# A change to a kernel

A Trainium2 kernel in Tile for eight cores. Each change is traced through the code before it is run; then its result is given, and at the end why.

## The inputs

From the reference program:

~~~python
D_MODEL = 2048
BATCH = 1
SEQ = 256
DEPTH = 1
GRID_W = 64
CTX_LEN = 256
LRU_WIDTH = D_MODEL // 2
LRU_HEADS = 8
LRU_HEAD_DIM = LRU_WIDTH // LRU_HEADS
LRU_C = 8.0
CONV_W = 4
CONV_LEFT = 2
SGU_WIDTH = D_MODEL // 2
SGU_GROUPS = 8
SGU_GROUP_DIM = SGU_WIDTH // SGU_GROUPS
CHUNK = 128
ROWS_PER_CHUNK = CHUNK // GRID_W
MIX_WIDTH = LRU_WIDTH + SGU_WIDTH
IN_WIDTH = 2 * LRU_WIDTH + 2 * SGU_WIDTH
PEER_HEADS = 8
PEER_NKEYS = 128
PEER_EXPERTS = PEER_NKEYS * PEER_NKEYS
PEER_QDIM = 256
PEER_HALF = PEER_QDIM // 2
PEER_TOPK = 16
PEER_BLOCK = 128
N_MOD = 6
EPS = 1e-6
kernel_name = "hybrid_rglru_sgu_peer_prefix_dit"
_drawn_inputs = setup_float32
def setup_float32(seed: int = 0) -> dict:
    key = jax.random.key(0)
    ks = jax.random.split(key, 32)
    f32 = jnp.float32
    D = D_MODEL
    def nrm(k, shape, scale):
        return jax.random.normal(k, shape, f32) * scale
    u_a = jax.random.uniform(ks[14], (DEPTH, 2, LRU_WIDTH), f32, 0.9, 0.999)
    s_a = u_a ** (1.0 / LRU_C)
    lru_lambda = jnp.log(s_a) - jnp.log1p(-s_a)
    return {
        "x": nrm(ks[0], (BATCH, SEQ, D), 1.0),
        "c": nrm(ks[1], (BATCH, D), 1.0),
        "ctx": nrm(ks[2], (BATCH, CTX_LEN, D), 1.0),
        "c_ctx": nrm(ks[3], (D,), 1.0),
        "w_mod": nrm(ks[4], (DEPTH, D, N_MOD * D), D ** -0.5),
        "b_mod": nrm(ks[5], (DEPTH, N_MOD * D), 0.02),
        "norm1_g": 1.0 + nrm(ks[6], (DEPTH, D), 0.02),
        "norm2_g": 1.0 + nrm(ks[7], (DEPTH, D), 0.02),
        "w_in": nrm(ks[8], (DEPTH, D, IN_WIDTH), D ** -0.5),
        "conv_w": nrm(ks[9], (DEPTH, CONV_W, LRU_WIDTH), CONV_W ** -0.5),
        "conv_b": nrm(ks[10], (DEPTH, LRU_WIDTH), 0.02),
        "lru_wa": nrm(ks[11], (DEPTH, 2, LRU_HEADS, LRU_HEAD_DIM, LRU_HEAD_DIM), LRU_HEAD_DIM ** -0.5),
        "lru_ba": nrm(ks[12], (DEPTH, 2, LRU_WIDTH), 0.02),
        "lru_wx": nrm(ks[13], (DEPTH, 2, LRU_HEADS, LRU_HEAD_DIM, LRU_HEAD_DIM), LRU_HEAD_DIM ** -0.5),
        "lru_bx": nrm(ks[15], (DEPTH, 2, LRU_WIDTH), 0.02),
        "lru_lambda": lru_lambda,
        "sgu_w": nrm(ks[16], (DEPTH, SGU_GROUPS, CHUNK, CHUNK), CHUNK ** -0.5),
        "sgu_b": nrm(ks[17], (DEPTH, SGU_GROUPS, CHUNK), 0.02),
        "w_out": nrm(ks[18], (DEPTH, MIX_WIDTH, D), MIX_WIDTH ** -0.5),
        "peer_wq": nrm(ks[19], (DEPTH, D, PEER_HEADS * PEER_QDIM), D ** -0.5),
        "peer_k1": nrm(ks[20], (DEPTH, PEER_HEADS, PEER_NKEYS, PEER_HALF), PEER_HALF ** -0.5),
        "peer_k2": nrm(ks[21], (DEPTH, PEER_HEADS, PEER_NKEYS, PEER_HALF), PEER_HALF ** -0.5),
        "peer_u": nrm(ks[22], (DEPTH, PEER_EXPERTS, D), D ** -0.5),
        "peer_v": nrm(ks[23], (DEPTH, PEER_EXPERTS, D), PEER_HEADS ** -0.5),
        "final_g": 1.0 + nrm(ks[24], (D,), 0.02),
    }
def setup_float32(seed=0):
    import zlib
    import numpy as np
    out = dict(_drawn_inputs(seed))
    spreads = {}
    factors = {'norm1_g': 2.949,
     'norm2_g': 6.639,
     'lru_ba': 8.0,
     'lru_bx': 8.0,
     'sgu_b': 8.0,
     'final_g': 2.917}
    for name, (base, spread) in spreads.items():
        noise = np.random.default_rng([zlib.crc32(name.encode()), seed]).standard_normal(out[name].shape)
        drawn = base * np.exp(spread * noise) if base else spread * noise
        out[name] = __import__('jax').numpy.asarray(drawn.astype(out[name].dtype))
    for name, factor in factors.items():
        out[name] = (out[name] * factor).astype(out[name].dtype)
    return out
def setup_inputs():
    return {k: jnp.asarray(v).astype(jnp.bfloat16) for k, v in setup_float32(0).items()}
~~~

## The kernel

This version passes the check below.

~~~python
import math
from concourse import bass, mybir
from concourse.masks import make_identity
AX = ("core_a", "core_b", "hbm")
BF = mybir.dt.bfloat16
F32 = mybir.dt.float32
U32 = mybir.dt.uint32
A = mybir.AluOpType
AF = mybir.ActivationFunctionType
GROUPS = [list(range(8))]
K = 1024
LN_EXP = "natural_log_exp_and_others"
GELU = "gelu_apprx_tanh_and_others"
EXP_TANH = "exp_and_others"
ET = mybir.EngineType
def input_shard_spec():
    return {
        "x": (None, None, AX),
        "ctx": (None, None, AX),
        "w_in": (None, AX, None),
        "norm1_g": (None, AX),
        "norm2_g": (None, AX),
        "final_g": (AX,),
        "conv_w": (None, None, AX),
        "conv_b": (None, AX),
        "lru_wa": (None, None, AX, None, None),
        "lru_ba": (None, None, AX),
        "lru_wx": (None, None, AX, None, None),
        "lru_bx": (None, None, AX),
        "lru_lambda": (None, None, AX),
        "sgu_w": (None, AX, None, None),
        "sgu_b": (None, AX, None),
        "w_out": (None, None, AX),
        "peer_wq": (None, None, AX),
        "peer_k1": (None, AX, None, None),
        "peer_k2": (None, AX, None, None),
        "peer_u": (None, AX, None),
        "peer_v": (None, AX, None),
    }
def kernel(tc, ins, outs):
    nc = tc.nc
    with (
        tc.sbuf_pool(name="big", bufs=1) as big,
        tc.sbuf_pool(name="small", bufs=1) as sm,
        tc.psum_pool(name="ps", bufs=1) as ps,
        tc.manual_schedule(engines={ET.PE, ET.Activation, ET.DVE, ET.SP}),
    ):
        body(tc, nc, ins, outs, big, sm, ps)
def body(tc, nc, ins, outs, big, sm, ps):
    V, S, T, G = nc.vector, nc.scalar, nc.tensor, nc.gpsimd
    act = S.activation
    sync = mybir.DependencyInfo(mybir.DependencyClass.Sync, mybir.DependencyReason.DATA)
    use_table = S.preload_act_table_set
    bulk = []
    limit = [1572864]
    def load(out, in_, size=262144):
        i = nc.sync.dma_start(out=out, in_=in_)
        total, n = size, len(bulk)
        while n and total <= limit[0]:
            n -= 1
            total += bulk[n][1]
        if total > limit[0]:
            tc.add_manual_dep(i.ins, bulk[n][0].ins.name, sync, reason="bounded queue")
        bulk.append((i, size))
        return i
    def small(out, in_):
        nc.sync.dma_start(out=out, in_=in_)
    nstream = [0]
    def gather(dst, src, pattern, form="repeat", **kw):
        nstream[0] += 1
        with tc.collective(replica_groups=GROUPS, shared_outs=[dst], sems=1, stream=f"s{nstream[0]}") as cc:
            (recv,) = cc.sems
            inc = cc.remote_dma_broadcast_einops(dst, src, remote_sem=recv, **{form: pattern}, **kw)
            cc.wait_inc(recv, inc, acquire=[dst])
    A2A = "R p S f -> S p R f"
    AG = "R p f -> S p R f"
    ZG = "R (i b) f -> S (R i) b f"
    def at(name, shape, dt, off):
        return big.tile(shape, dt, name=name, offset=int(off * K))
    def mm(name, shape=(128, 512), dt=F32):
        return ps.tile(list(shape), dt, name=name, tag="mm", bufs=4)
    def psm(name, shape, dt=F32):
        return ps.tile(list(shape), dt, name=name, tag="sm", bufs=2)
    def ptr(name, shape, dt=BF):
        return ps.tile(list(shape), dt, name=name, tag="tr", bufs=2)
    flip = [0]
    last = [None]
    def evac(dst, src, eng=None):
        flip[0] ^= 1
        if eng is None:
            eng = "AV"[flip[0]]
        last[0] = {"V": V.tensor_copy, "A": S.copy, "P": G.tensor_copy}[eng](dst, src)
        return last[0]
    def hold(i, after):
        tc.add_manual_dep(i.ins, after.ins.name, sync, reason="after the exchange")
    cc_t = sm.tile([128, 2, 16], BF, name="cc_t")
    S.dma_start(out=cc_t[:, 0, :], in_=ins["c"][0].rearrange("(p k) -> p k", k=16))
    S.dma_start(out=cc_t[:, 1, :], in_=ins["c_ctx"].rearrange("(p k) -> p k", k=16))
    xin = at("xin", [128, 2, 2, 256], BF, 40)
    nc.sync.dma_start(out=xin[:, 0], in_=ins["ctx"][0].rearrange("(a p) d -> p a d", p=128))
    S.dma_start(out=xin[:, 1], in_=ins["x"][0].rearrange("(a p) d -> p a d", p=128))
    ng = sm.tile([128, 3, 2], BF, name="ng")
    vr2 = sm.tile([11, 128], BF, name="vr2")
    two = lambda a: a.rearrange("(p h) -> p h", h=2)
    S.dma_start(out=ng[:, 0, :], in_=two(ins["norm1_g"][0]))
    wi = at("wi", [128, 2, 4096], BF, 80)
    wsrc = ins["w_in"][0].rearrange("(p h) n -> p h n", p=128)
    def load_wi(s, hs=(0, 1)):
        for h in hs:
            load(wi[:, h, 1024 * s:1024 * s + 1024], wsrc[:, h, 1024 * s:1024 * s + 1024])
    pid = nc.sync.partition_id()
    wmod = ins["w_mod"][0].rearrange("(p k) n -> p k n", k=16)
    def load_wm(j, off, n=4, after=None):
        t = at(f"wm{j}", [128, 16, 256], BF, off)
        m = 16 // n
        for h in range(n):
            i = load(t[:, m * h:m * h + m, :], wmod[:, m * h:m * h + m, bass.ds(pid * 256 + j * 2048, 256)], 1048576 // n)
            if after is not None and h == 0:
                hold(i, after)
        return t
    bm = sm.tile([1, 6, 256], BF, name="bm")
    wm = {0: load_wm(0, 64, 2)}
    small(bm[:], ins["b_mod"].rearrange("o (j n) -> o j n", j=6)[:, :, bass.ds(pid * 256, 256)])
    wm[1] = load_wm(1, 72)
    limit[0] = 1048576
    load_wi(0)
    load_wi(3)
    wg = at("wg", [128, 4, 128], BF, 48)
    small(wg[:, 0:2, :], ins["lru_wa"][0, :, 0].rearrange("d i j -> i d j"))
    small(wg[:, 2:4, :], ins["lru_wx"][0, :, 0].rearrange("d i j -> i d j"))
    load_wi(1)
    load_wi(2)
    idn = sm.tile([128, 128], BF, name="idn")
    make_identity(nc, idn[:])
    idf = sm.tile([128, 128], F32, name="idf")
    make_identity(nc, idf[:])
    eps = sm.tile([128, 2], F32, name="eps")
    V.memset(eps[:, 0:1], 1e-6)
    V.memset(eps[:, 1:2], -math.log(2.0))
    mhalf = sm.tile([128, 2], F32, name="mhalf")
    V.memset(mhalf[:], -0.5)
    ones256 = at("ones256", [128, 256], BF, 63)
    V.memset(ones256[:], 1.0)
    onef = sm.tile([128, 1], F32, name="onef")
    V.memset(onef[:], 1.0)
    ones = sm.tile([128, 128], BF, name="ones")
    V.memset(ones[:], 1.0)
    brow = sm.tile([1, 4], BF, name="brow")
    V.memset(brow[:], 0.0)
    V.memset(brow[:, 0:1], 1.0)
    V.memset(brow[:, 2:3], 1.0)
    io128 = sm.tile([128, 128], BF, name="io128")
    G.iota(io128[:], [[1, 128]], base=0, channel_multiplier=0, allow_small_or_imprecise_dtypes=True)
    io16 = sm.tile([128, 16], BF, name="io16")
    G.iota(io16[:], [[1, 16]], base=0, channel_multiplier=0, allow_small_or_imprecise_dtypes=True)
    use_table(LN_EXP)
    cf = sm.tile([128, 32], F32, name="cf")
    V.tensor_scalar(cf[:], cc_t[:].rearrange("p a k -> p (a k)"), -80.0, None, A.max)
    ce = sm.tile([128, 32], F32, name="ce")
    act(ce[:], cf[:], AF.Exp, scale=-1.0)
    V.tensor_scalar(ce[:], ce[:], 1.0, None, A.add)
    V.reciprocal(ce[:], ce[:])
    V.tensor_tensor(cf[:], ce[:], cc_t[:].rearrange("p a k -> p (a k)"), A.mult)
    smat = sm.tile([128, 16, 2, 2], BF, name="smat")
    cfv = cf[:].rearrange("p (a k) -> p k a", a=2)
    V.tensor_copy(smat[:, :, :, 0], cfv)
    V.tensor_tensor(smat[:, :, :, 1], cfv, smat[:, :, :, 0], A.subtract)
    xsq = at("xsq", [128, 256], BF, 47)
    sx = sm.tile([128, 4], F32, name="sx")
    for i in range(4):
        act(xsq[:], xin[:, i // 2, i % 2], AF.Square, accum_out=sx[:, i:i + 1])
    sxg = sm.tile([128, 8, 4], F32, name="sxg")
    gather(sxg[:], sx[:], AG)
    r0 = 0
    for name, n in (("conv_w", 4), ("conv_b", 1), ("lru_ba", 2), ("lru_bx", 2), ("lru_lambda", 2)):
        src = ins[name][0]
        G.dma_start(out=vr2[r0:r0 + n, :], in_=src.unsqueeze(0) if name == "conv_b" else src)
        r0 += n
    tx = psm("tx", [128, 2, 256], BF)
    for a in range(2):
        for h in range(2):
            T.transpose(tx[:, h, 128 * a:128 * a + 128], xin[:, 1, a, h:256:2], idn[:])
    xT = at("xT", [128, 2, 256], BF, 46)
    V.tensor_copy(xT[:], tx[:])
    vt = sm.tile([128, 17], F32, name="vt")
    V.tensor_copy(vt[:, 0:2], ng[:, 0, :])
    md = sm.tile([128, 6, 2, 2], F32, name="md")
    pmod = {}
    def mod_mm(j, ks=range(16)):
        first, last_ = j != 4 and j != 3, j != 2 and j != 4
        if ks[0] == 0:
            if j < 2:
                pmod[j] = psm(f"pmod{j}", [128, 2, 4])[:]
            elif j == 2:
                pmod["all"] = ptr("pmod", (128, 3, 2, 4), F32)
            if j >= 2:
                pmod[j] = pmod["all"][:, j - 2]
            for h in range(2):
                T.matmul(pmod[j][:, h, :], bm[:, j, h:256:2], brow[:], start=h == 0 and first, stop=False)
        for k in ks:
            for h in range(2):
                T.matmul(pmod[j][:, h, :], wm[j][:, k, h:256:2],
                         smat[:, k].rearrange("p a b -> p (a b)"), start=False, stop=k == 15 and h == 1 and last_)
    def mod_red(j):
        V.tensor_reduce(md[:, j], pmod[j].rearrange("p h (s b) -> p h s b", b=2), mybir.AxisListType.X, A.add)
    def mod(j):
        mod_mm(j)
        mod_red(j)
    def warm_up(n, src=None, pool=mm):
        w = pool("warm", [128, 256])
        for _ in range(n):
            T.matmul(w[:], idn[:], ones256[:] if src is None else src, start=True, stop=True)
    mod_mm(0)
    mod_mm(1, range(8))
    warm_up(3)
    rx = sm.tile([128, 4], F32, name="rx")
    V.tensor_reduce(rx[:], sxg[:].rearrange("p r f -> p f r"), mybir.AxisListType.X, A.add)
    mod_red(0)
    act(rx[:], rx[:], AF.Ln, scale=1.0 / 2048, bias=eps[:, 0:1])
    act(rx[:], rx[:], AF.Exp, scale=-0.5)
    xn = at("xn", [128, 2, 2, 256], BF, 42)
    tpx = ptr("tpx", [128, 2, 512])
    for i in range(4):
        V.tensor_scalar(xn[:, i // 2, i % 2], xin[:, i // 2, i % 2], rx[:, i:i + 1], None, A.mult)
        for h in range(2):
            T.transpose(tpx[:, h, 128 * i:128 * i + 128], xn[:, i // 2, i % 2, h:256:2], idn[:])
    N1, CW, CB, BA, LAM, N2, FG = 0, 2, 6, 7, 11, 13, 15
    mod_mm(1, range(8, 16))
    mod_red(1)
    warm_up(3)
    pmm = sm.tile([128, 2, 2], F32, name="pmm")
    for h in range(2):
        V.tensor_scalar(pmm[:, h, :], md[:, 1, h, :], 1.0, vt[:, N1 + h:N1 + h + 1], A.add, A.mult)
    hn = at("hn", [128, 2, 512], BF, 44)
    for s in range(2):
        m = 1 - s
        act(hn[:, 0, 256 * s:256 * s + 256], tpx[:, 0, 256 * s:256 * s + 256], AF.Identity, scale=pmm[:, 0, m:m + 1],
            bias=md[:, 0, 0, m:m + 1])
        V.tensor_scalar(hn[:, 1, 256 * s:256 * s + 256], tpx[:, 1, 256 * s:256 * s + 256], pmm[:, 1, m:m + 1],
                        md[:, 0, 1, m:m + 1], A.mult, A.add)
    def proj(name, sec, s, off, eng=None):
        snd = at(f"{name}s", [128, 8, 256], BF, off)
        rcv = at(f"{name}r", [128, 8, 256], BF, off + 20)
        for q in range(4):
            p = mm(f"{name}p", (128, 2, 256))
            for i in range(2):
                c0 = 1024 * sec + 128 * (2 * q + i)
                for h in range(2):
                    T.matmul(p[:, i], wi[:, h, c0:c0 + 128], hn[:, h, 256 * s:256 * s + 256], start=h == 0, stop=h == 1)
            evac(snd[:, 2 * q:2 * q + 2, :], p[:], eng)
        gather(rcv[:], snd[:], A2A, form="rearrange")
        return rcv
    def reduce8(out, rcv):
        for r in range(8):
            T.matmul(out, idn[:], rcv[:, r, :], start=r == 0, stop=r == 7)
    vsn = at("vsn", [128, 8, 256], BF, 16)
    rv_ = at("rv", [128, 8, 256], BF, 36)
    def proj_v(n):
        for q in range(2):
            p = mm("vp", (128, 4, 128))
            for h in range(2):
                T.matmul(p[:].rearrange("p a b -> p (a b)"), hn[:, h, 256 + 128 * n:384 + 128 * n],
                         wi[:, h, 3072 + 512 * q:3584 + 512 * q], start=h == 0, stop=h == 1)
            evac(vsn[:, 4 * q:4 * q + 4, 128 * n:128 * n + 128], p[:], "VA"[n])
    rxc = proj("xc", 0, 0, 0)
    rxl = proj("xl", 0, 1, 4)
    small(ng[:, 1, :], two(ins["norm2_g"][0]))
    small(ng[:, 2, :], two(ins["final_g"]))
    wm[2] = load_wm(2, 152, after=last[0])
    kk = at("kk", [128, 3, 128], BF, 49)
    small(kk[:, 0, :], ins["peer_k1"][0, 0])
    small(kk[:, 1, :], ins["peer_k2"][0, 0])
    small(kk[:, 2, :], ins["sgu_w"][0, 0])
    bs = sm.tile([1, 128], BF, name="bs")
    small(bs[:], ins["sgu_b"][0])
    wm[4] = load_wm(4, 169)
    wm[3] = load_wm(3, 161)
    tv2 = psm("tv2", [128, 11], BF)
    T.transpose(tv2[:], vr2[:], idn[0:11, 0:11])
    V.tensor_copy(vt[:, 2:13], tv2[:])
    spa = sm.tile([128, 2], F32, name="spa")
    spb = sm.tile([128, 2], F32, name="spb")
    act(spa[:], vt[:, LAM:LAM + 2], AF.Abs)
    act(spa[:], spa[:], AF.Exp, scale=-1.0)
    act(spa[:], spa[:], AF.Ln, bias=1.0)
    use_table(GELU)
    kt = sm.tile([128, 3, 128], BF, name="kt")
    xc = at("xc", [128, 2, 256], F32, 96)
    xcb = at("xcb", [128, 2, 256], BF, 98)
    th = at("th", [128, 4, 2, 256], F32, 100)
    av = at("av", [128, 2, 2, 256], F32, 112)
    sq = at("sq", [128, 2, 2, 256], F32, 116)
    bv = at("bv", [128, 2, 2, 256], F32, 120)
    hh = at("hh", [128, 2, 2, 256], F32, 124)
    gg = at("gg", [128, 256], F32, 99)
    gv = at("gv", [128, 2, 128], F32, 108)
    gu = at("gu", [128, 256], F32, 109)
    def conv(s, rcv):
        px = mm(f"px{s}", (128, 256))
        reduce8(px[:], rcv)
        o = xc[:, s]
        act(o, px[:], AF.Identity, scale=vt[:, CW + 2:CW + 3], bias=vt[:, CB:CB + 1])
        for kk_, sh in ((0, -2), (1, -1), (3, 1)):
            a0, a1 = max(0, -sh), 256 - max(0, sh)
            V.scalar_tensor_tensor(o[:, a0:a1], px[:, a0 + sh:a1 + sh], vt[:, CW + kk_:CW + kk_ + 1], o[:, a0:a1],
                                   A.mult, A.add)
        V.tensor_copy(xcb[:, s], o)
    def tanhs(s):
        for i in range(2):
            p = mm(f"gate{s}{i}", (128, 2, 256))
            for d in range(2):
                T.matmul(p[:, d], wg[:, 2 * i + d, :], xcb[:, s], start=True, stop=True)
            for d in range(2):
                act(th[:, 2 * i + d, s], p[:, d], AF.Tanh, scale=0.5, bias=hba[:, 2 * i + d:2 * i + d + 1])
    def inputs(s):
        x = xc[:, s].unsqueeze(1).broadcast_to((128, 2, 256))
        G.tensor_tensor(bv[:, :, s], th[:, 2:4, s], x, A.mult)
        G.tensor_tensor(bv[:, :, s], bv[:, :, s], x, A.add)
    st = sm.tile([128, 2, 6], F32, name="st")
    mv = sm.tile([128, 2, 2], F32, name="mv")
    rs = sm.tile([128, 2], F32, name="rs")
    pmix = psm("pmix", [128, 2, 128])
    proj_v(0)
    hba = sm.tile([128, 4], F32, name="hba")
    V.tensor_scalar(hba[:], vt[:, BA:BA + 4], 0.5, None, A.mult)
    V.tensor_scalar(spb[:], vt[:, LAM:LAM + 2], -1.0, 0.0, A.mult, A.max)
    V.tensor_tensor(spa[:], spa[:], spb[:], A.add)
    V.tensor_scalar(spa[:], spa[:], -4.0, None, A.mult)
    gsn = at("gsn", [128, 8, 256], BF, 8)
    rg_ = at("gr", [128, 8, 256], BF, 28)
    usn = at("usn", [128, 8, 256], BF, 12)
    ru_ = at("ru", [128, 8, 256], BF, 32)
    def part(name, sec, q):
        p = mm(name, (128, 2, 256))
        for i in range(2):
            c0 = 1024 * sec + 128 * (2 * q + i)
            for h in range(2):
                T.matmul(p[:, i], wi[:, h, c0:c0 + 128], hn[:, h, 256:512], start=h == 0, stop=h == 1)
        return p
    def g_part(q):
        p = part("gp", 1, q)
        evac(gsn[:, 2 * q:2 * q + 2, :], p[:], "V")
    conv(0, rxc)
    proj_v(1)
    gather(rv_[:], vsn[:], A2A, form="rearrange")
    conv(1, rxl)
    tanhs(0)
    inputs(0)
    g_part(0)
    g_part(1)
    tanhs(1)
    inputs(1)
    pv = ptr("pv", (128, 256), F32)
    reduce8(pv[:], rv_)
    act(gv[:].rearrange("p a b -> p (a b)"), pv[:], AF.Gelu_apprx_tanh)
    g_part(2)
    for n in range(2):
        V.bn_stats(st[:, n, :], gv[:, n, :])
        V.bn_aggr(mv[:, n, :], st[:, n, :])
    V.tensor_scalar(rs[:], mv[:, :, 1], 1e-6, None, A.add)
    G.tensor_tensor(rs[:], rs[:], mhalf[:], A.pow)
    g_part(3)
    gather(rg_[:], gsn[:], A2A, form="rearrange")
    tk = psm("tk", [128, 3, 128], BF)
    for i in range(3):
        T.transpose(tk[:, i, :], kk[:, i, :], idn[:])
    up = [part("up", 2, q) for q in range(4)]
    u_evac = lambda q, eng: evac(usn[:, 2 * q:2 * q + 2, :], up[q][:], eng)
    use_table(LN_EXP)
    fl = lambda a: a.rearrange("p s t -> p (s t)")
    for d in range(2):
        act(fl(av[:, d]), fl(th[:, d]), AF.Exp, scale=spa[:, d:d + 1], bias=spa[:, d:d + 1])
    for d in range(2):
        V.scalar_tensor_tensor(fl(sq[:, d]), fl(av[:, d]), 0.99999994, fl(av[:, d]), A.min, A.mult)
    u_evac(0, "A")
    for d in range(2):
        act(fl(sq[:, d]), fl(sq[:, d]), AF.Ln, scale=-1.0, bias=1.0)
        act(fl(sq[:, d]), fl(sq[:, d]), AF.Exp, scale=0.5, bias=eps[:, 1:2])
        if d == 0:
            u_sent = u_evac(1, "A")
    def drive(d, s, e=G):
        e.tensor_tensor(bv[:, d, s], bv[:, d, s], sq[:, d, s], A.mult)
    def scan(d, s):
        r = slice(None, None, -1) if d else slice(None)
        init = 0.0 if s == 0 else (hh[:, 1, 0, 0:1] if d else hh[:, 0, 0, 255:256])
        V.tensor_tensor_scan(hh[:, d, s, r], av[:, d, s, r], bv[:, d, s, r], init, A.mult, A.add)
    u_evac(2, "V")
    u_evac(3, "V")
    drive(0, 1)
    gather(ru_[:], usn[:], A2A, form="rearrange")
    drive(1, 1)
    drive(0, 0, V)
    scan(0, 0)
    scan(0, 1)
    wo = at("wo", [128, 16, 256], BF, 185)
    wos = ins["w_out"][0].rearrange("(k p) n -> p k n", p=128)
    for h in range(3):
        i = load(wo[:, 4 * h:4 * h + 4], wos[:, 4 * h:4 * h + 4])
        if h == 0:
            hold(i, u_sent)
    vn = at("vn", [128, 2, 128], BF, 111)
    mod_mm(2)
    mod_mm(4)
    mod_mm(3, range(8))
    S.copy(kt[:], tk[:])
    use_table(GELU)
    for n in range(2):
        V.tensor_scalar(vn[:, n, :], gv[:, n, :], mv[:, n, 0:1], rs[:, n:n + 1], A.subtract, A.mult)
    pg = mm("pg", (128, 256))
    reduce8(pg[:], rg_)
    act(gg[:], pg[:], AF.Gelu_apprx_tanh)
    warm_up(1)
    mod_mm(3, range(8, 16))
    for n in range(2):
        T.matmul(pmix[:, n, :], vn[:, n, :], kt[:, 2, :], start=True, stop=False)
        T.matmul(pmix[:, n, :], ones[0:1, :], bs[:], start=False, stop=True)
    pu = mm("pu", (128, 256))
    reduce8(pu[:], ru_)
    act(gu[:], pu[:], AF.Gelu_apprx_tanh)
    use_table(LN_EXP)
    drive(1, 0, V)
    scan(1, 0)
    scan(1, 1)
    yl = sm.tile([128, 256], BF, name="yl")
    ysum = at("ysum", [128, 256], F32, 110)
    V.tensor_tensor(ysum[:], hh[:, 0, 1], hh[:, 1, 1], A.add)
    V.tensor_tensor(yl[:], ysum[:], gg[:], A.mult)
    yla = at("yla", [128, 8, 256], BF, 68)
    gather(yla[:], yl[:], AG)
    warm_up(10)
    ysg = sm.tile([128, 256], BF, name="ysg")
    ys_ready = V.tensor_tensor(ysg[:], gu[:], pmix[:].rearrange("p a b -> p (a b)"), A.mult)
    V.tensor_copy(vt[:, 13:17], ng[:, 1:3, :].rearrange("p a h -> p (a h)"))
    ysa = at("ysa", [128, 8, 256], BF, 64)
    gather(ysa[:], ysg[:], AG)
    us = ins["peer_u"][0].rearrange("(p k) n -> p k n", p=128)
    vs = ins["peer_v"][0].rearrange("(p k) n -> p k n", p=128)
    ust = {}
    utk = {}
    ON_PE = (0, 1)
    def u_half(k, after=None):
        h = k % 2
        if h == 0:
            ust[k // 2] = at(f"ust{k // 2}", [128, 2, 2048], BF, 128 + 8 * (k // 2 % 3))
        t = ust[k // 2]
        if k not in ON_PE:
            for a in range(4):
                src = us[:, k, 512 * a:512 * a + 512].rearrange("(g j) c -> j g c", g=4)
                load(t[32 * a:32 * a + 32, h].rearrange("j (g c) -> j g c", g=4), src, 131072)
            return
        for g in range(2):
            c = slice(1024 * g, 1024 * g + 1024)
            i = load(t[:, h, c], us[:, k, c])
            if after is not None:
                tc.add_manual_dep(i.ins, after.ins.name, sync, reason="after the exchange")
    def u_load(k2):
        for h in range(2):
            u_half(2 * k2 + h)
    vt_ = [None] * 16
    def v_load(c, after=None):
        t = at(f"v{c}", [128, 2, 2048], BF, 64 + 8 * c)
        for h in range(2):
            for g in range(2):
                i = load(t[:, h, 1024 * g:1024 * g + 1024], vs[:, 2 * c + h, 1024 * g:1024 * g + 1024])
                if after is not None and (h, g) == (1, 0):
                    hold(i, after)
            vt_[2 * c + h] = t[:, h]
    def u_tr(k, engines, pool=ptr):
        utk[k] = at(f"ut{k}", [128, 16, 128], BF, 4 * k)
        src = ust[k // 2][:, k % 2]
        for g in range(2):
            tp = pool("tpu", [128, 8, 128], BF)
            for j in range(8):
                T.transpose(tp[:, j, :], src[:, 8 * g + j:2048:16], idn[:])
            (V.tensor_copy if engines[g] == "V" else S.copy)(utk[k][:, 8 * g:8 * g + 8, :], tp[:])
    def u_dve(k, parts=1):
        utk[k] = at(f"ut{k}", [128, 8, 128], F32, 4 * k)
        src = ust[k // 2][:].bitcast(F32)[:, k % 2].rearrange("p (g i b) -> p g b i", g=4, b=8)
        dst = utk[k][:].rearrange("p b (g j) -> p g b j", g=4)
        m = 8 // parts
        for q in range(parts):
            V.transpose(dst[:, :, m * q:m * q + m], src[:, :, m * q:m * q + m])
    def u(k):
        if k not in ON_PE:
            u_dve(k)
    def u_cols(k, j):
        if k in ON_PE:
            return utk[k][:, j, :]
        return utk[k][:].bitcast(BF)[:, j // 2, j % 2:256:2]
    wq = at("wq", [128, 16, 256], BF, 177)
    wqs = ins["peer_wq"][0].rearrange("(p b) n -> p b n", b=16)
    hold(load(wo[:, 12:16], wos[:, 12:16]), ys_ready)
    for h in range(4):
        load(wq[:, 4 * h:4 * h + 4], wqs[:, 4 * h:4 * h + 4])
    V.tensor_reduce(md[:, 2:5], pmod["all"][:].rearrange("p j h (s b) -> p j h s b", b=2), mybir.AxisListType.X, A.add)
    a2v = sm.tile([128, 2], F32, name="a2v")
    for h in range(2):
        V.tensor_scalar(a2v[:, h:h + 1], md[:, 4, h, 0:1], 1.0, vt[:, N2 + h:N2 + h + 1], A.add, A.mult)
    x1 = sm.tile([128, 2, 256], F32, name="x1")
    zmf = [at(f"zm{h}", [128, 130], F32, 106 + h) for h in range(2)]
    zgf = [at(f"zg{h}", [128, 8, 130], F32, 152 + 4.0625 * h) for h in range(2)]
    zm = [z[:].bitcast(BF) for z in zmf]
    x1q = at("x1q", [128, 2, 256], BF, 118)
    po = [mm(f"po{h}", (128, 256)) for h in range(2)]
    for k in range(8):
        for h in range(2):
            T.matmul(po[h][:], wo[:, k, h:256:2], yla[:, k, :], start=k == 0, stop=False)
    for h in range(2):
        V.tensor_copy(zm[h][:, 256:257], md[:, 3, h, 0:1])
        V.memset(zm[h][:, 257:258], 0.0)
    V.memset(zmf[0][:, 129:130], 0.0)
    V.memset(zmf[1][:, 129:130], 0.0)
    pss = psm("pss", [128, 1])
    psq = psm("psq", [128, 1])
    for h in range(2):
        for k in range(8):
            T.matmul(po[h][:], wo[:, 8 + k, h:256:2], ysa[:, k, :], start=False, stop=k == 7)
        V.scalar_tensor_tensor(x1[:, h, :], po[h][:], md[:, 2, h, 0:1], xT[:, h, :], A.mult, A.add)
        V.tensor_scalar(zm[h][:, 0:256], x1[:, h, :], a2v[:, h:h + 1], None, A.mult)
        gather(zgf[h][:], zmf[h][:], ZG, sizes={"i": 16})
        act(x1q[:, h, :], x1[:, h, :], AF.Square)
    warm_up(6)
    for t in range(2):
        p1 = (pss, psq)[t]
        for h in range(2):
            T.matmul(p1[:], x1q[:, h, 128 * t:128 * t + 128], ones[:, 0:1], start=h == 0, stop=h == 1)
    ssl = sm.tile([128, 2], F32, name="ssl")
    V.tensor_copy(ssl[:, 0:1], pss[:])
    z_sent = V.tensor_copy(ssl[:, 1:2], psq[:])
    ssg = sm.tile([128, 8, 2], F32, name="ssg")
    gather(ssg[:], ssl[:], AG)
    zg = [z[:].bitcast(BF) for z in zgf]
    warm_up(12)
    u_half(0, z_sent)
    u_half(1)
    u_load(1)
    qT = at("qT", [128, 2, 256], BF, 104)
    qf = at("qf", [128, 2, 256], F32, 112)
    qb = sm.tile([128, 2], F32, name="qb")
    zr = lambda b: zg[b % 2][:, b // 2, 0:257]
    korder = list(range(0, 16, 2)) + list(range(1, 16, 2))
    pq = [mm(f"pq{i}", (128, 257)) for i in range(2)]
    for i in range(2):
        for k in korder:
            T.matmul(pq[i][:], wq[:, k, 128 * i:128 * i + 128], zr(k), start=k == 0, stop=k == 15)
        if i:
            break
        ssr = sm.tile([128, 2], F32, name="ssr")
        V.tensor_reduce(ssr[:], ssg[:].rearrange("p r f -> p f r"), mybir.AxisListType.X, A.add)
        prs = psm("prs", [128, 256])
        for t in range(2):
            ssb = at(f"ssb{t}", [128, 128], F32, 116 + t / 2)
            V.tensor_copy(ssb[:], ssr[:, t:t + 1].broadcast_to((128, 128)))
            T.matmul(prs[:, 128 * t:128 * t + 128], ssb[:], idf[:], start=True, stop=True)
        rstd = sm.tile([128, 256], F32, name="rstd")
        act(rstd[:], prs[:], AF.Ln, scale=1.0 / 2048, bias=eps[:, 0:1])
        act(rstd[:], rstd[:], AF.Exp, scale=-0.5)
    zn = at("zn", [128, 2, 8, 257], BF, 176.5)
    for b in range(2):
        G.tensor_copy(zn[:, b, :, 256:257], zg[b][:, :, 256:257])
        for g in range(2):
            r = slice(4 * g, 4 * g + 4)
            G.tensor_tensor(zn[:, b, r, 0:256], zg[b][:, r, 0:256], rstd[:].unsqueeze(1).broadcast_to((128, 4, 256)),
                            A.mult)
    for i in range(2):
        p = pq[i]
        V.tensor_copy(qb[:, i:i + 1], p[:, 256:257])
        V.tensor_tensor(qf[:, i, :], p[:, 0:256], rstd[:], A.mult)
        V.tensor_scalar(qT[:, i, :], qf[:, i, :], qb[:, i:i + 1], None, A.add)
    v16 = sm.tile([128, 2, 2, 16], F32, name="v16")
    i16 = sm.tile([128, 2, 2, 16], U32, name="i16")
    c16 = sm.tile([128, 2, 16], F32, name="c16")
    f16 = sm.tile([128, 2, 16], U32, name="f16")
    psc = []
    u_tr(0, "AA")
    limit[0] = 1048576
    u_load(2)
    for t in range(2):
        p = psm(f"psc{t}", (128, 2, 128))
        for i in range(2):
            T.matmul(p[:, i, :], qT[:, i, 128 * t:128 * t + 128], kt[:, i, :], start=True, stop=True)
        psc.append(p)
    u_tr(1, "AA", mm)
    steps = []
    def do(fn, *a, **kw):
        steps.append(lambda: fn(*a, **kw))
    def top16(*groups):
        for a in (0, 8):
            for val, idx, src, tmp in groups:
                do(V.max, val[:, a:a + 8], tmp if a else src)
            for val, idx, src, tmp in groups:
                do(V.max_index, idx[:, a:a + 8], val[:, a:a + 8], tmp if a else src)
            for val, idx, src, tmp in groups:
                if not a:
                    do(V.match_replace, tmp, val[:, 0:8], src, -3.0e38)
    sct = [at(f"sct{t}", [128, 2, 128], F32, 160.5 + t) for t in range(2)]
    cand = [at(f"cand{t}", [128, 16, 16], F32, 162.5 + t) for t in range(2)]
    ctmp = [at(f"ctmp{t}", [128, 256], F32, 164.5 + t) for t in range(2)]
    eqs = [at(f"eq{i}", [128, 32, 16], BF, 166.5 + i) for i in range(2)]
    for t in range(2):
        top16(*((v16[:, t, i], i16[:, t, i], psc[t][:, i, :], sct[t][:, i]) for i in range(2)))
    for t in range(2):
        do(V.tensor_tensor, cand[t][:], v16[:, t, 0].unsqueeze(2).broadcast_to((128, 16, 16)),
           v16[:, t, 1].unsqueeze(1).broadcast_to((128, 16, 16)), A.add)
    top16(*((c16[:, t], f16[:, t], cand[t][:].rearrange("p a b -> p (a b)"), ctmp[t][:]) for t in range(2)))
    ge = sm.tile([128, 2, 16], F32, name="ge")
    gs = sm.tile([128, 2], F32, name="gs")
    do(V.tensor_tensor, ge[:], c16[:], c16[:, :, 0:1].broadcast_to((128, 2, 16)), A.subtract)
    for t in range(2):
        do(act, ge[:, t], ge[:, t], AF.Exp, accum_out=gs[:, t:t + 1])
    do(use_table, GELU)
    n_softmax = len(steps)
    rt = sm.tile([128, 2, 3, 16], BF, name="rt")
    i16f = sm.tile([128, 2, 2, 16], BF, name="i16f")
    do(G.tensor_copy, i16f[:].rearrange("p i t a -> p t i a"), i16[:])
    ab = sm.tile([128, 2, 2, 16], U32, name="ab")
    do(V.tensor_scalar, ab[:, 0], f16[:], 4, None, A.logical_shift_right)
    do(V.tensor_scalar, ab[:, 1], f16[:], 15, None, A.bitwise_and)
    abf = sm.tile([128, 64, 2], BF, name="abf")
    do(V.tensor_copy, abf[:], ab[:].rearrange("p i t j -> p (i t j)").unsqueeze(2).broadcast_to((128, 64, 2)))
    esel = sm.tile([128, 2, 2, 16], U32, name="esel")
    eself = sm.tile([128, 32], F32, name="eself")[:]
    b4 = (128, 32, 8, 2)
    io4 = io16[:].rearrange("p (a b) -> p a b", b=2).unsqueeze(1).broadcast_to(b4)
    def select(i, e):
        eq = eqs[i]
        e4 = eq[:].rearrange("p (t j) a -> p t j a", j=16)
        pick = i16f[:, i].unsqueeze(2).broadcast_to((128, 2, 16, 16))
        do(V.tensor_tensor, eq[:].rearrange("p g (a b) -> p g a b", b=2), io4,
           abf[:, 32 * i:32 * i + 32].unsqueeze(2).broadcast_to(b4), A.is_equal)
        do(e.tensor_tensor, e4, e4, pick, A.mult)
        for n in (8, 4, 2):
            do(e.tensor_tensor, eq[:, :, 0:n], eq[:, :, 0:n], eq[:, :, n:2 * n], A.add)
        total = eself if e is G else esel[:, i].rearrange("p t j -> p (t j)")
        do(e.tensor_tensor, total.unsqueeze(2), eq[:, :, 0:1], eq[:, :, 1:2], A.add)
        if e is G:
            do(G.tensor_copy, esel[:, i].rearrange("p t j -> p (t j)"), total)
    select(1, G)
    n_pool = len(steps)
    do(V.reciprocal, gs[:], gs[:])
    do(V.tensor_tensor, rt[:, :, 2, :], ge[:], gs[:].unsqueeze(2).broadcast_to((128, 2, 16)), A.mult)
    select(0, V)
    eu = sm.tile([128, 4, 2, 16], U32, name="eu")
    do(V.tensor_scalar, eu[:, 0], esel[:, 0], 112, None, A.bitwise_and)
    do(V.tensor_scalar, eu[:, 1], esel[:, 0], 15, 3, A.bitwise_and, A.logical_shift_left)
    do(V.tensor_scalar, eu[:, 2], esel[:, 1], 15, None, A.bitwise_and)
    do(V.tensor_scalar, eu[:, 3], esel[:, 1], 4, None, A.logical_shift_right)
    for j in range(2):
        do(V.tensor_tensor, rt[:, :, j, :], eu[:, j], eu[:, 2 + j], A.add)
    actb = at("actb", [128, 16, 256], BF, 168.5)
    ub = sm.tile([128, 16], F32, name="ub")
    gsend = [at(f"gsend{h}", [128, 8, 16, 16], BF, 120 + 4 * h) for h in range(2)]
    grecv = [at(f"grecv{h}", [128, 8, 16, 16], BF, (185, 16.25)[h]) for h in range(2)]
    rgd = sm.tile([128, 3, 64], BF, name="rgd")
    iob = io128[:].rearrange("p (a b) -> p a b", b=2).unsqueeze(1).broadcast_to((128, 8, 64, 2))
    oh = {}
    def route():
        prt = psm("prt", [16, 3, 256], BF)
        for t in range(2):
            for j in range(3):
                T.transpose(prt[:, j, 128 * t:128 * t + 128], rt[:, t, j, :], idn[:])
        rts = at("rts", [16, 3, 512], BF, 112)
        S.copy(rts[:].rearrange("s j (t b) -> s (j t) b", b=2),
               prt[:].rearrange("s j t -> s (j t)").unsqueeze(2).broadcast_to((16, 768, 2)))
        gather(rgd[:], rts[:], "R s j (S t) -> S (R s) j t", form="rearrange")
    def onehot(c):
        sl = lambda j: rgd[:, j, 16 * c:16 * c + 16].rearrange("p (t b) -> p t b", b=2).unsqueeze(2).broadcast_to((128, 8, 64, 2))
        off = (160.5, 164.5, 152, 156)[c]
        ohb = at(f"ohb{c}", [128, 8, 64, 2], BF, off)
        oha = at(f"oha{c}", [128, 8, 64, 2], BF, off + 2)
        oh[c] = (ohb, oha)
        parts = [
            lambda: V.tensor_tensor(oha[:], iob, sl(0), A.is_equal),
            lambda: (G if c % 2 else V).tensor_tensor(oha[:], oha[:], sl(2), A.mult),
            lambda: V.tensor_tensor(ohb[:], iob, sl(1), A.is_equal),
        ]
        return parts
    def gates(c, engines=(S, S)):
        ohb, oha = oh[c]
        for g in range(2):
            p = mm(f"pG{c}{g}", (128, 4, 128))
            for t in range(4):
                T.matmul(p[:, t, :], ohb[:, 4 * g + t].rearrange("p a b -> p (a b)"),
                         oha[:, 4 * g + t].rearrange("p a b -> p (a b)"), start=True, stop=True)
            t0 = 8 * (c % 2) + 4 * g
            i = (V.tensor_copy if engines[g] is V else S.copy)(gsend[c // 2][:].rearrange("p c k t -> p t (c k)")[:, t0:t0 + 4, :], p[:])
        return i
    def send_gates(h):
        gather(grecv[h][:].rearrange("p r k t -> p r (k t)"), gsend[h][:].rearrange("p c k t -> p c (k t)"),
               "R p S f -> S p R f", form="rearrange")
    N_RAW = 3
    N_EV = 5
    raw = at("raw", [128, N_RAW, 256], F32, 112)
    def gelu(k):
        src = actb[:, k, :] if k < N_EV else pact[k][:, 0:256]
        if k >= N_EV:
            S.copy(ub[:, k:k + 1], pact[k][:, 256:257])
        act(actb[:, k, :], src, AF.Gelu_apprx_tanh, bias=ub[:, k:k + 1])
    def gate(k):
        for h in range(2):
            a = actb[:, k, :].rearrange("p (r h t) -> p h r t", r=8, h=2)[:, h]
            V.tensor_tensor(a, a, grecv[h][:, :, k, :], A.mult)
    n_gelu = n_gate = 0
    vq = list(range(8))
    pact = {}
    def evac_act(k):
        S.copy(ub[:, k:k + 1], pact[k][:, 256:257])
        if k < N_RAW:
            S.copy(raw[:, k], pact[k][:, 0:256])
            G.tensor_tensor(actb[:, k, :], raw[:, k], rstd[:], A.mult)
        else:
            S.copy(actb[:, k, :], pact[k][:, 0:256])
    def step(n):
        for _ in range(min(n, len(steps))):
            steps.pop(0)()
    for k in range(16):
        if k == 0:
            step(10)
            u(2)
            step(5)
            u(3)
            step(5)
            u_load(3)
            u_load(4)
            v_load(vq.pop(0))
        p = pact[k] = mm("pact", (128, 257)) if k < 12 or k == 14 else psm("pact", (128, 257))
        for n, j in enumerate(korder if k < 4 else range(16)):
            T.matmul(p[:], u_cols(k, j), zr(j) if k < N_RAW else zn[:, j % 2, j // 2], start=n == 0, stop=n == 15)
            if k == 13 and n == 7:
                gates(2)
                gates_sent = gates(3, (S, V))
        if k == 8:
            route()
            v_load(vq.pop(0))
            u(10)
            u(11)
            u(12)
            ohs = [onehot(c) for c in range(4)]
            for c, n in ((1, 0), (1, 1), (3, 0), (3, 1), (0, 0), (0, 1), (0, 2), (1, 2)):
                ohs[c][n]()
            u(13)
            for c, n in ((2, 0), (2, 1), (2, 2), (3, 2)):
                ohs[c][n]()
            u(14)
        if k + 2 in ON_PE:
            u_tr(k + 2, "AA")
        if 1 <= k <= N_EV:
            evac_act(k - 1)
        if k == 2:
            step(2)
            u(4)
            step(6)
            u(5)
            u_load(5)
            step(4)
        if k == 4:
            u(6)
            step(n_pool - 32)
            u(7)
            u_load(6)
            u(8)
            step(100)
            u_dve(9, 2)
            u_load(7)
            v_load(vq.pop(0))
        if k >= 5:
            while n_gelu < k:
                gelu(n_gelu)
                n_gelu += 1
        if k == 12:
            for c in (0, 1):
                gates(c)
            send_gates(0)
        if k == 13:
            send_gates(1)
            u(15)
        if k >= 14:
            while n_gate < n_gelu - 1:
                gate(n_gate)
                n_gate += 1
    gelu(15)
    while n_gate < 16:
        gate(n_gate)
        n_gate += 1
    for c in vq:
        v_load(c, gates_sent if c == vq[0] else None)
    wm[5] = load_wm(5, 128)
    use_table(LN_EXP)
    ops = [at("op0", [128, 8, 2, 128], BF, 24)]
    rgs = [at("rg0", [128, 8, 2, 128], BF, 8.25)]
    flat = lambda a: a[:].rearrange("p s h t -> p s (h t)")
    vcol = lambda k, j: vt_[k][:, 256 * (j // 2) + j % 2:256 * (j // 2) + 256:2]
    def first_half():
        acc = [mm(f"acc{q}", (128, 4, 128)) for q in range(4)]
        for k in range(16):
            for j in range(16):
                T.matmul(acc[j // 4][:, j % 4], vcol(k, j), actb[:, k, 0:128], start=k == 0 and j % 4 == 0,
                         stop=k == 15 and j % 4 == 3)
        mod5(range(8))
        for q in range(4):
            evac(ops[0][:, 2 * q:2 * q + 2].rearrange("p s h t -> p (s h t)"), acc[q][:].rearrange("p a t -> p (a t)"))
        gather(flat(rgs[0]), flat(ops[0]), A2A, form="rearrange")
        mod5(range(8, 16))
    m5 = at("m5acc", [128, 256], F32, 57)
    def mod5(ks):
        for k in ks:
            if k == 0:
                V.tensor_scalar(m5[:], wm[5][:, 0], cf[:, 0:1], None, A.mult)
            else:
                V.scalar_tensor_tensor(m5[:], wm[5][:, k], cf[:, k:k + 1], m5[:], A.mult, A.add)
    def mod5_sum(acc):
        p = ptr("pmod5", (128, 2, 1), F32)
        for h in range(2):
            T.matmul(p[:, h], acc[:, h:256:2], onef[:], start=True, stop=False)
            T.matmul(p[:, h], bm[:, 5, h:256:2], brow[:, 0:1], start=False, stop=True)
        V.tensor_copy(md[:, 5, :, 0:1], p[:])
    op1 = [at(f"op1{h}", [128, 8, 128], BF, 28 + 2 * h) for h in range(2)]
    rg1 = [at(f"rg1{h}", [128, 8, 128], BF, 12.25 + 2 * h) for h in range(2)]
    def second_half(h, between):
        for s in range(8):
            p = psm("pout", (128, 128)) if h == 0 and s < 4 else mm("pout", (128, 128))
            for k in range(16):
                T.matmul(p[:], vcol(k, 2 * s + h), actb[:, k, 128:256], start=k == 0, stop=k == 15)
            evac(op1[h][:, s, :], p[:], "A")
            if s in between:
                between[s]()
        gather(rg1[h][:], op1[h][:], A2A, form="rearrange")
    fgs = [None, None]
    state = {}
    def finish(t, h):
        if h == 0:
            state[t] = dict(
                x2=at(f"x2{t}", [128, 2, 128], F32, 44 + t),
                x2q=at(f"x2q{t}", [128, 2, 128], BF, 43 + t / 2),
                x2b=at(f"x2b{t}", [128, 2, 128], BF, 46 + t / 2),
                finf=at(f"fin{t}", [128, 130], F32, 41 + t),
            )
            V.memset(state[t]["finf"][:, 129:130], 0.0)
        x2, x2q, x2b, finf = (state[t][n] for n in ("x2", "x2q", "x2b", "finf"))
        if (t, h) == (1, 1):
            p = mm(f"psum{t}{h}", (128, 128))
            for r in range(8):
                T.matmul(p[:], idn[:], rg1[h][:, r], start=r == 0, stop=r == 7)
        else:
            p = at(f"psum{t}{h}", [128, 128], F32, 48 + t + h / 2)
            parts = rgs[0][:, :, h] if t == 0 else rg1[h][:]
            V.tensor_reduce(p[:], parts.rearrange("p r t -> p t r"), mybir.AxisListType.X, A.add)
        V.scalar_tensor_tensor(x2[:, h], p[:], md[:, 5, h, 0:1], x1[:, h, 128 * t:128 * t + 128], A.mult, A.add)
        V.tensor_scalar(x2b[:, h], x2[:, h], vt[:, FG + h:FG + h + 1], None, A.mult)
        act(x2q[:, h, :], x2[:, h], AF.Square)
    def emit(t, h):
        x2, x2q, x2b, finf = (state[t][n] for n in ("x2", "x2q", "x2b", "finf"))
        fin = finf[:].bitcast(BF)[:, 0:256].rearrange("t (p h) -> t h p", h=2)
        tf = ptr(f"tf{t}{h}", [128, 128])
        T.transpose(tf[:], x2b[:, h], idn[:])
        V.tensor_copy(fin[:, h], tf[:])
        if h == 0:
            return
        pf = psm(f"pf{t}", [128, 1])
        for i in range(2):
            T.matmul(pf[:], x2q[:, i, :], ones[:, 0:1], start=i == 0, stop=i == 1)
        act(finf[:, 128:129], pf[:], AF.Copy, scale=1.0 / 2048)
        fgs[t] = at(f"fg{t}", [128, 8, 130], F32, 4.125 * t)
        gather(fgs[t][:], finf[:], AG)
    def output(t):
        fgf = fgs[t]
        fg = fgf[:].bitcast(BF)
        fs = sm.tile([128, 1], F32, name=f"fs{t}")
        V.tensor_reduce(fs[:], fgf[:, :, 128:129].rearrange("p r f -> p f r"), mybir.AxisListType.X, A.add)
        act(fs[:], fs[:], AF.Ln, bias=eps[:, 0:1])
        act(fs[:], fs[:], AF.Exp, scale=-0.5)
        ot = at(f"ot{t}", [128, 8, 256], BF, 33 + 4 * t)
        for e, r in (("VA"[t], slice(6, 8)), ("V", slice(0, 2)), ("V", slice(2, 4)), ("V", slice(4, 6))):
            if e == "A":
                act(ot[:, r], fg[:, r, 0:256], AF.Copy, scale=fs[:, 0:1])
            else:
                V.tensor_scalar(ot[:, r], fg[:, r, 0:256], fs[:, 0:1], None, A.mult)
            (S if e == "A" else nc.sync).dma_start(
                out=outs[0][0, 128 * t:128 * t + 128, 256 * r.start:256 * r.stop],
                in_=ot[:, r].rearrange("p r d -> p (r d)"))
    first_half()
    def both():
        finish(0, 0)
        finish(0, 1)
    def both_out():
        emit(0, 0)
        emit(0, 1)
    second_half(0, {6: lambda: mod5_sum(m5), 7: both})
    second_half(1, {2: both_out, 3: lambda: finish(1, 0), 4: lambda: output(0), 5: lambda: emit(1, 0)})
    finish(1, 1)
    emit(1, 1)
    output(1)
~~~

## The check

Each version is built for the chip and then run in the instruction-level simulator with its race detector on. The run must end, and the outputs must be finite and agree with the reference within bounds. A version can fail by a data race, a semaphore race, a deadlock, NaN or inf, wrong values, a read of memory that it has not written, or a refusal by the build. The simulator fills memory that was never written with NaN and refuses most reads of bytes that still belong to an earlier tile. Tile gives a tile its slot at its first write; tiles of one tag take their slots in the order in which the code first writes them, while other ready work may be reordered; a deadlock over slots is found when the kernel is built.

## Change 1, to the kernel above

~~~diff
--- before.py
+++ after.py
@@ -875,9 +875,17 @@
                 act(ot[:, r], fg[:, r, 0:256], AF.Copy, scale=fs[:, 0:1])
             else:
                 V.tensor_scalar(ot[:, r], fg[:, r, 0:256], fs[:, 0:1], None, A.mult)
-            (S if e == "A" else nc.sync).dma_start(
-                out=outs[0][0, 128 * t:128 * t + 128, 256 * r.start:256 * r.stop],
-                in_=ot[:, r].rearrange("p r d -> p (r d)"))
+            stores.append((S if e == "A" else nc.sync, t, r, ot))
+            if t == 1:
+                store()
+    stores = []
+    def store(after=None):
+        while stores:
+            q, t, r, ot = stores.pop(0)
+            i = q.dma_start(out=outs[0][0, 128 * t:128 * t + 128, 256 * r.start:256 * r.stop],
+                            in_=ot[:, r].rearrange("p r d -> p (r d)"))
+            if after is not None:
+                hold(i, after)
     first_half()
     def both():
         finish(0, 0)
@@ -887,6 +895,8 @@
         emit(0, 1)
     second_half(0, {6: lambda: mod5_sum(m5), 7: both})
     second_half(1, {2: both_out, 3: lambda: finish(1, 0), 4: lambda: output(0), 5: lambda: emit(1, 0)})
+    store(last[0])
+    warm_up(10)
     finish(1, 1)
     emit(1, 1)
     output(1)
~~~

### Trace

1. The hunks in order.
 - `output`: the direct `dma_start` is replaced by `stores.append((S if e == "A" else nc.sync, t, r, ot))`, and for `t == 1` by a call of `store()`. It touches `ot0`, `ot1` and the DRAM output.
 - New list `stores` and function `store(after=None)`: pops each entry, issues the DMA, and optionally calls `hold(i, after)`.
 - Tail: `store(last[0])` after `second_half(1, ...)`. It touches the SP queue and one manual dependency per store.
 - Tail: `warm_up(10)` before `finish(1, 1)`. It touches a PSUM tile of tag "mm" and reads `idn` and `ones256`.

2. Names. `stores` and `store` are bound in `body` after `def output` but before `first_half()`. `output` first runs inside `second_half(1, ...)` at `4: lambda: output(0)`, so both closures are bound by then. The local names `t, r, ot` inside `store` belong to `store`. No name fault.

3. Does each store carry the right slice? `output(0)` makes four entries: e is "V" for all, since `"VA"[0]` is "V", so q is `nc.sync`; r is 6:8, 0:2, 2:4, 4:6. `output(1)` first appends an "A" entry on `S`, then `store()` empties the list at once, then three sync entries likewise. Each entry keeps its own `ot` object, and columns `256 * r.start : 256 * r.stop` are as before. All eight stores are issued, with the list empty before `output(1)` because `store(last[0])` drained the four of t = 0.

4. What is `last[0]` at `store(last[0])`? `evac` sets it, and the last evac is `evac(op1[h][:, s, :], p[:], "A")` with h = 1, s = 7. `emit` uses `V.tensor_copy` directly, not `evac`, and `finish` does not call `evac` either. So the stores wait for the ScalarE copy of s = 7. That copy depends on PE matmuls with `actb` and `vcol`, not on any store. Is there a cycle through SP? The SP work after these stores is the three sync stores of `output(1)`, and earlier loads come before in program order. No cycle from this edge.

5. Does the delay endanger `ot0`'s bytes? `ot0` is at 33 K, 8 × 256 × 2 = 4096 B, so 33–37 K; `ot1` is 37–41 K, and `fin0` starts at 41 K. Tiles allocated after `ot0`: `fg1` at 4.125–8.1875 K, `x21` at 45–46 K, `fin1` at 42 K, `psum10` at 49–49.5 K. None lies in 33–37 K. The bytes stay with `ot0` until the stores have read them, so this closes on the offsets.

6. PSUM of `warm_up(10)`. `w = pool("warm", [128, 256])` takes tag "mm", bufs 4. In `second_half(1)` eight "mm" pouts are made, each freed by its ScalarE copy; "warm" is the ninth and waits for the copy of s = 4 or so. `psum11`, from `finish(1, 1)`, follows as the tenth. Each waits only for a copy earlier in program order. `w` is 1 KiB, inside one bank. Each matmul has `start=True, stop=True`, a plain overwrite. No reader of `w` exists, as in the earlier warm-ups. Nothing stalls here.

7. Operands of `warm_up(10)`: `T.matmul(w[:], idn[:], ones256[:] if src is None else src, ...)` with src None. `idn` is in pool `sm`, with no offset given and tag by its own name, so it lives on. `ones256` is `at("ones256", [128, 256], BF, 63)`: 512 B per partition at 63–63.5 K in `big`, a placed tile whose neighbourhood is reused. Who else owns 63–63.5 K?

8. The `ut` tiles: `utk[k] = at(f"ut{k}", [128, 8, 128], F32, 4 * k)`. For k = 15 the offset is 60 K and the size is 8 × 128 × 4 = 4096 B, so 60–64 K. That covers 63–63.5 K. `ysa` starts at 64 K and does not; `ut14` is 56–60 K and does not. So exactly `ut15` overlaps `ones256`.

9. When is `ut15` written relative to the reads of `ones256`? `u(15)` runs in `if k == 13`, calling `V.transpose(dst[...], src[...])`. Before the change, the last reader of `ones256` is the `warm_up(12)` after `gather(ssg[:], ...)`, well before the `for k in range(16)` loop. No later call of `warm_up` stands in the passing code. So `ones256` was released before `ut15` needed its bytes.

10. After the change, the final accessors of `ones256` are the ten new matmuls after `second_half(1, ...)`. A tile's release depends on all of its accessors, so `ones256` is released only after these. `ut15` receives its place at its first write, the `V.transpose` of `u(15)`, and its bytes are not free until that release.

11. Follow the waiting. The VectorE transpose of `u(15)` waits for the release of `ones256`, which waits for the new PE matmuls. `tc.manual_schedule(engines={ET.PE, ET.Activation, ET.DVE, ET.SP})` names PE and DVE; with these in written order, the new matmuls come behind the k = 15 matmuls, whose stationary operand is `u_cols(15, j)`, that is `utk[15]`. Those need the transpose that is waiting. Cycle: transpose → release → late warm-up → k = 15 matmuls → transpose.

12. Could freer reordering break the cycle by moving the warm-up matmuls ahead? They read only `idn` and `ones256`, but their "warm" slot of tag "mm" follows in written order after the pouts and `acc` tiles. Those pouts need `actb`, and `first_half` contracts over k = 0..15 including `actb[:, 15]`, which comes from `pact[15]`, computed with `ut15`. The slot order of the tag closes the cycle even without fixed PE order.

13. Could it instead appear as a stale read? That would need `ut15` to take the bytes while `ones256` still has accessors. The release rule in step 10 forbids that placement, so the read of foreign bytes would come only if releases ignored the late reader. The slot wait is met first, at the scheduling stage of the build.

14. Remaining: `hold` uses a `sync` dependency from an ACT instruction to an SP DMA, the same kind used for loads elsewhere. `output(1)`'s stores go without a hold, so the only data they wait for is that of their `ot1` writes. No second fault found.

15. Weighing: the store rewrite traces clean. The certain fault is `warm_up(10)` reading `ones256` after `ut15` has been laid over 63–63.5 K. It makes `ut15` wait for a reader that itself needs `ut15`. The forecast is a deadlock over placement, found by the build; a read of another tile's bytes is the less likely alternative.

Verdict before the run: it deadlocks (chance of passing: 3 in 100).

### Result

The version deadlocked.

~~~text
concourse.bass_interp.DeadlockException: Deadlock detected!
Tile ut15_1549 (needed by I-1550, InstStreamTranspose from kernel.py::482) is waiting for a slot of tag 'offset=61440 bytes=4096 bufs=1 align_bytes=32' of pool 'big' (bufs=1); live tiles on the bytes of that tag's free slots: ones256_153.
If tiles on the same bytes must be live at the same time, give one of them other bytes, for example with offset= or a larger ring window.
Core 0, ins I-1570, InstTensorTensor from kernel.py::702 deadlocked waiting for instruction I-1550, InstStreamTranspose from kernel.py::482 to start in instruction I-1570
Core 0, ins I-1571, InstTensorTensor from kernel.py::702 deadlocked waiting for instruction I-1570, InstTensorTensor from kernel.py::702 to start in instruction I-1571
Core 0, ins I-1572, InstTensorTensor from kernel.py::702 deadlocked waiting for instruction I-1571, InstTensorTensor from kernel.py::702 to start in instruction I-1572
Core 0, ins I-1579, InstTensorTensor from kernels/tile_own
~~~

## Trying a fix

Steps 8 to 11 found it: `ut15`, 4096 bytes at 61440, waits for `ones256` at 64512, held by the added `warm_up(10)`. A repair must supply another live, written [128, 256] bf16 operand; `yl` in pool `sm` fits and shares no placed bytes.

~~~diff
--- before.py
+++ after.py
@@ -897,5 +897,5 @@
     second_half(1, {2: both_out, 3: lambda: finish(1, 0), 4: lambda: output(0), 5: lambda: emit(1, 0)})
     store(last[0])
-    warm_up(10)
+    warm_up(10, yl[:])
     finish(1, 1)
     emit(1, 1)
~~~

The last reader of `ones256` is again the `warm_up(12)` before the k loop, so `ut15` gets its bytes. `yl` is bf16, written before its gather, never rewritten, and in `sm` without an offset, so its longer life blocks no slot. The one "warm" tile of tag "mm" waits only for an earlier copy. The hidden risk is the held stores: they wait for an earlier ScalarE copy, and `ot0` keeps 33 to 37 K. That risk is small. Chance of passing: 93 in 100.

The patched version passed the check.

The run confirms that the version builds and passes with `yl[:]` as the operand; the patched version was not run on a chip. The patch cures the fault and gives up nothing of the change: the deferred stores and all ten late matmuls stay. The try says that a repair must supply another operand, which is too strong: placing `ones256` in pool `sm`, as `ones` is, would also take it off the bytes of `ut15`. That was not run.

## Why change 1 failed

The rule that decides the case is that a tile's release depends on all its accessors. Of tiles placed by offset that overlap, Tile keeps the first writes in program order, and each waits for the last use of the tiles written earlier on its bytes. So `ut15` waits for the added matmuls, and they need `ut15` themselves. The message confirms the live tile. In the passing kernel the last reader of `ones256` was `warm_up(12)` after `gather(ssg[:], ...)`, ahead of the k loop, so the same overlap did no harm. The build stops while the instructions are being ordered, so no program exists and nothing reaches a chip.

The trace in hindsight. The forecast was right, and steps 8 to 11 decided it.

One statement is false, without effect on the forecast. Step 5 lists `x21`, `fin1` and `psum10` among the tiles allocated after `ot0`, but `finish(1, 0)` makes them at s = 3, ahead of `output(0)` at s = 4. None of them lies in 33 to 37 K, so the conclusion of step 5 stands. Step 11 leaned on written order under `tc.manual_schedule`, whose effect is not spelled out in the code. Step 12 removed that dependence through the "mm" tag and `actb[:, 15]`.

The result settles step 13: a slot wait, not a stale read. The patched version keeps the deferred stores, `store(last[0])` and the ten late matmuls and passes, which bears out the conclusions of steps 3 to 6 and 14 for the check.

To carry over. When a change adds a late read of a tile with a fixed offset, list the tiles that later take those bytes, and check whether the new reader itself needs one of them.
